# A change to a kernel

A Trainium2 kernel in raw Bass. Each change is traced through the code before it is run; then its result is given, and at the end why.

## The inputs

From the reference program:

~~~python
D_MODEL = 1024
BATCH = 1
SEQ = 256
DEPTH = 2
N_MIXERS = 4
GROUP_WIDTH = D_MODEL // N_MIXERS
HEADS = 4
HEAD_DIM = GROUP_WIDTH // HEADS
CONV_WIDTH = 3
SGU_CHUNK = 128
GLA_KEY_DIM = HEAD_DIM // 2
GLA_GATE_RANK = 16
GLA_GATE_NORMALIZER = 16.0
LA_CHUNK = 16
D_FF = 2816
N_EXPERTS = 8
TOP_K = 2
D_FF_EXPERT = 3584
N_MOD = 6
N_DENSE_LAYERS = (DEPTH + 1) // 2
N_MOE_LAYERS = DEPTH // 2
EPS = 1e-6
PROJ_SIZES = (
    GROUP_WIDTH, GROUP_WIDTH, GROUP_WIDTH,
    GROUP_WIDTH, GROUP_WIDTH,
    HEADS * GLA_KEY_DIM, HEADS * GLA_KEY_DIM, GROUP_WIDTH,
    GLA_GATE_RANK, GROUP_WIDTH,
    GROUP_WIDTH, GROUP_WIDTH, GROUP_WIDTH, GROUP_WIDTH,
)
IN_PROJ_WIDTH = sum(PROJ_SIZES)
N_EVEN = (DEPTH + 1) // 2
N_ODD = DEPTH // 2
RMS_EPS = 1e-6
GDN_HEADS = 4
GDN_DK = 128
GDN_DV = 128
GDN_QK_W = GDN_HEADS * GDN_DK
GDN_V_W = GDN_HEADS * GDN_DV
GDN_CONV = 4
GDN_CHUNK = 64
POOL_WINDOWS = (2, 4, 8, 16)
POOL_GROUPS = len(POOL_WINDOWS)
POOL_GROUP_W = 128
ATT_DH = 128
def setup_inputs(seed=0):
    out = dict(first_inputs(seed))
    for name, value in second_inputs(seed + 1).items():
        if name != "x":
            out[name + "_2"] = value
    return out
def setup_inputs(seed=0):
    import zlib
    import numpy as np
    out = dict(_drawn_inputs(seed))
    spreads = {}
    factors = {'norm_mix_g': 2.978,
     'norm_ffn_g': 3.814,
     'final_norm_g': 2.713,
     'sgu_norm_g': 8.0,
     'sgu_b': 8.0,
     'gla_b_gate': 6.918,
     'gla_norm_g': 8.0,
     'hgrn_lower_bounds': 5.284,
     'hgrn_norm_g': 8.0,
     'ada_b_2': 3.76,
     'norm_mix_2': 8.0,
     'norm_ffn_2': 6.972,
     'gdn_norm_2': 8.0,
     'pool_scale_2': 2.834,
     'att_q_norm_2': 8.0,
     'att_k_norm_2': 21.583,
     'ffn_conv_b_2': 26.535}
    for name, (base, spread) in spreads.items():
        noise = np.random.default_rng([zlib.crc32(name.encode()), seed]).standard_normal(out[name].shape)
        drawn = base * np.exp(spread * noise) if base else spread * noise
        out[name] = jnp.asarray(drawn.astype(out[name].dtype))
    for name, factor in factors.items():
        out[name] = (out[name] * factor).astype(out[name].dtype)
    return out
~~~

## The kernel

This version passes the check below. Parts that the changes do not touch are left out, as marked.

~~~python
from contextlib import ExitStack
import concourse.bass as bass
import numpy as np
from concourse import mybir
F32 = mybir.dt.float32
F32R = mybir.dt.float32r
ALU = mybir.AluOpType
ACT = mybir.ActivationFunctionType
AX = mybir.AxisListType.X
P = 128
D = 1024
KD = D // P
T = 256
NT = T // P
EPS = 1e-6
SLOT = 2048
COLS = 256
RING = 6
MODS = 6 * KD
MOD_SLOTS = MODS * P // COLS
MOD_LEAD = 2 * KD * P // COLS
MOD_GROUP = 3
MOD_WIDE = SLOT
MOD_BLOCKS = MODS * P // MOD_WIDE
D_FF = 2816
D_FFE = 3584
EXPERTS = 8
DENSE_CHUNKS = D_FF // COLS
EXPERT_CHUNKS = D_FFE // COLS
# ... lines 30 to 35 left out
ATT_GROUPS = 3
# ... lines 37 to 46 left out
class Steps:
    def __init__(self, sem, names):
        self.sem, self.names, self.count = sem, names.split(), 0
    def step(self, name):
        assert self.names[self.count % len(self.names)] == name, (name, self.names[self.count % len(self.names)])
        self.count += 1
        return self.sem, 1
    def at(self, name, use):
        return self.sem, use * len(self.names) + self.names.index(name) + 1
# ... lines 56 to 62 left out
    at, place = 0, {}
# ... lines 64 to 115 left out
    at, out = 0, {}
# ... lines 117 to 120 left out
def build_program(nc, x_in, params_in, consts_in, stream_in, out, plan=PLAN):
# ... lines 122 to 126 left out
    with ExitStack() as ctx:
        def sb(name, shape):
            return ctx.enter_context(nc.sbuf_tensor(name, shape, F32))
        def sem(name):
            return ctx.enter_context(nc.semaphore(name))
        def steps(name, names):
            return Steps(sem(name), names)
        work_n = 16888
        down_high = ctx.enter_context(nc.sbuf_tensor("down_high", [P, D], F32R))
# ... lines 136 to 153 left out
        flag = ctx.enter_context(nc.sbuf_tensor("flag", [P, 1], mybir.dt.int32))
# ... lines 155 to 164 left out
        def bank(i, a=0, b=512):
            return banks[i][:, a:b] if i < 6 else pair[:, 512 * (i - 6) + a:512 * (i - 6) + b]
        def const(name):
            a, n = const_at[name]
            return consts[:, a:a + n]
# ... lines 170 to 174 left out
        def take(n):
            taken[0] += n
            assert taken[0] <= work_n, taken[0]
            return work[:, taken[0] - n:taken[0]]
# ... lines 179 to 207 left out
        used = [taken[0]]
        taken[0] = 0
        logits = take(NT * 8).rearrange("p (t e) -> p t e", t=NT)
        rk_gt = take(64).rearrange("p (a b) -> p a b", a=8)
        rk_eq = take(64).rearrange("p (a b) -> p a b", a=8)
        rank = take(NT * 8).rearrange("p (t e) -> p t e", t=NT)
        top = take(NT)
# ... lines 215 to 227 stand in the diff
        up_high = [rounded["hT"][:, :, :].rearrange("p k t -> p (k t)"), pflat_r[:, 2560:2560 + SLOT]]
        expert_out = pflat[:, 1024:2048]
        pick = pflat[:, 2048:2048 + NT * P].rearrange("p (t m) -> p t m", t=NT)
        put_back = pflat[:, 2304:2304 + T]
        taken[0] = 0
        qkv = take(12 * T).rearrange("p (n t) -> p n t", n=12)
# ... lines 234 to 237 left out
        spread = take(2 * 8 * P).rearrange("p (a n m) -> p a n m", a=2, n=8)
# ... lines 239 to 248 left out
        X = pflat[:, 0:1024].rearrange("p (t n) -> p t n", t=NT)
# ... lines 250 to 271 left out
        mod_ring = work[:, mod_at:mod_at + MOD_GROUP * SLOT].rearrange("p (b n) -> p b n", b=MOD_GROUP)
        mod_acc = work[:, work_n - MODS * P:work_n].rearrange("p (b n) -> p b n", b=MOD_BLOCKS)
# ... lines 274 to 280 left out
        weights_here = [sem(f"weights_here{i}") for i in range(RING)]
        weights_used = sem("weights_used")
        x_here, params_here, consts_here, stored = sem("x_here"), sem("params_here"), sem("consts_here"), sem("stored")
        cond_act = steps("cond_act", "cond")
        mod_here = [sem(f"mod_here{b}") for b in range(MOD_GROUP)]
        lead_here = [sem(f"lead_here{k}") for k in range(KD)]
        mod_part = sem("mod_part")
        mod_zero = steps("mod_zero", "zero")
# ... lines 289 to 292 left out
        ffn_out = sem("ffn_out")
# ... lines 294 to 297 left out
        ffn_half = sem("ffn_half")
        high_act = steps("high_act", "h")
        low_pool = steps("low_pool", "h")
        split_high = sem("split_high")
        split_low = sem("split_low")
        ffn_mid = sem("ffn_mid")
        ffn_silu = sem("ffn_silu")
        ffn_hid = sem("ffn_hid")
        ffn_conv = sem("ffn_conv")
        zero_pool = steps("zero_pool", "zero")
        lb_vec = steps("lb_vec", "max d sum inv lb om")
        lb_act = steps("lb_act", "exp")
# ... lines 310 to 313 left out
        hgrn_vec = steps("hgrn_vec", "add sig f key run dist ku")
        v_pool = steps("v_pool", "vg0 vg1 vh0 vh1")
        la_pe = steps("la_pe", " ".join(f"{n}{m}" for m in "gh" for n in ("tr", "sa", "sb", "u0", "u1", "o", "ms")))
        la_act = steps("la_act", " ".join(f"{n}{m}" for m in "gh" for n in ("ku", "osq", "root")))
        la_vec = steps("la_vec", " ".join(f"{n}{m}" for m in "gh" for n in (
            ["sa", "sb"] + [f"st{c}" for c in range(1, NCH)] + ["rn", "on", "y"])))
        sgu_pool = steps("sgu_pool", "w")
        sgu_act = steps("sgu_act", "sq root")
# ... lines 322 to 331 stand in the diff
            passes.append(dict(
# ... lines 333 to 338 stand in the diff
                tokens=sem(f"moe_tokens{r}"),
                up_high=sem(f"moe_up_high{r}"),
                up_low=sem(f"moe_up_low{r}"),
                down_high=sem(f"moe_down_high{r}"),
                down_low=sem(f"moe_down_low{r}"),
                hid_low=sem(f"moe_hid_low{r}"),
                silu=sem(f"moe_silu{r}"),
                hid=sem(f"moe_hid{r}"),
                turned=sem(f"moe_turned{r}"),
                hid_t=sem(f"moe_hid_t{r}"),
                outs=sem(f"moe_outs{r}"),
                scattered=sem(f"moe_scattered{r}"),
                added=sem(f"moe_added{r}")))
# ... lines 352 to 376 left out
        SPLITS = 2 * (DENSE_CHUNKS - 1)
# ... lines 378 to 405 left out
        def cond_of(m):
            return cond[:, 0 if plan[m].startswith("first") else 1, :]
# ... lines 408 to 441 left out
        def is_first(e, c=0):
            return isinstance(e, int) and e == 0 and c in (0, 1)
        def is_last(e, c=EXPERT_CHUNKS - 1):
            return isinstance(e, int) and e == EXPERTS - 1 and c == EXPERT_CHUNKS - 1
        def more_tokens(eng):
            eng.wait_ge(*moe_vec.at("flag", 0))
# ... lines 448 to 493 left out
        def _(pool):
            def first_mixers(l):
# ... lines 496 to 501 left out
                else:
                    pool.wait_ge(mod_part, KD)
                for buf in (gq, gqe, hq, hqe):
                    last = pool.memset(buf, 0.0)
                last.then_inc(*zero_pool.step("zero"))
# ... lines 507 to 524 left out
            def even_mixers(n):
# ... lines 526 to 550 left out
                last.then_inc(*gdn_pool.step("ident"))
            def feed_forward(n):
                first, before = place[f"ffn{n}"] + 2, dense_before[n] * SPLITS
# ... lines 554 to 556 left out
                def low(r, q):
                    at = (first + r // 2 * 3 + r % 2) % RING
                    pool.wait_ge(split_high, q + (before + 1))
                    pool.tensor_tensor(ring_r[:, at, :], ring[:, at, :], f32(w_high[r]), ALU.subtract)\
                        .then_inc(split_low, 1)
# ... lines 562 to 572 left out
        def _(act):
# ... lines 574 to 582 left out
            act.activation(lbw[:, 1:3, :], lbw[:, 1:3, :], ACT.Exp).then_inc(*lb_act.step("exp"))
            def norm(n, which):
# ... lines 585 to 591 left out
                act.wait_ge(*norm_pe.at("sum", u))
# ... lines 593 to 601 left out
            def load_modulation(m, group, blocks=range(MOD_GROUP)):
                act.wait_ge(mod_part, group * MOD_GROUP + (parts_before(m) - MOD_GROUP + blocks[-1] + 1))
# ... lines 604 to 620 left out
            def first_mixers(l):
                n = firsts[l]
                act.wait_ge(*glow_pe.at("glow", l))
                act.activation(glow[0:16, :], bank(4, 0, T)[0:16, :], ACT.Copy).then_inc(*gla_act.step("glow"))
# ... lines 625 to 652 left out
                for m in "gh":
                    w = 2 * P if m == "g" else 4 * P
                    act.wait_ge(*la_pe.at("tr" + m, l))
                    act.activation(ku_tok[:, 0:w], bank(5, 0, w), ACT.Copy).then_inc(*la_act.step("ku" + m))
# ... lines 657 to 660 left out
                       .then_inc(*la_act.step("root" + m))
            def router(n):
                act.wait_ge(*moe_pe.at("turned", 0))
                for b in range(4):
                    last = act.activation(h_tok[:, b // 2, b % 2 * 512:b % 2 * 512 + 512], bank(b), ACT.Copy)
                last.then_inc(*moe_act.step("turned"))
                act.wait_ge(*moe_vec.at("neg", 0))
# ... lines 668 to 680 stand in the diff
                    act.wait_ge(m["gathered"], e + 1)
                    for b in range(2):
                        act.activation(gathered_high[:, 4 * b:4 * b + 4, :],
                                       bank(6 + b).rearrange("p (k m) -> p k m", k=4), ACT.Copy)\
                           .then_inc(m["tokens_high"], 1)
                def high(half, s, e, i, free):
                    act.wait_ge(m["here"][(moe_first + s + half) % RING],
                                e * (16 * EXPERT_ROUNDS) + i * 16 + 16 * ((base + s + half) // RING + 1))
                    if free is not None:
                        act.wait_ge(m["used"], free + half)
                    act.activation(up_high[half], ring[:, (moe_first + s + half) % RING, :], ACT.Copy)\
# ... lines 692 to 704 left out
                def visit(e):
                    def step(i, u, c):
                        g = e * EXPERT_CHUNKS + i * 2 + u
                        if c in MOD_LOADS and r == 0 and next_layer < len(plan):
                            load_modulation(next_layer, e, [MOD_LOADS.index(c)])
                        two_on = not (isinstance(e, int) and e == EXPERTS - 1 and c in (EXPERT_CHUNKS - 2, EXPERT_CHUNKS - 1))
                        act.wait_ge(m["turned"], g + 1)
                        if not is_first(e, c):
                            act.wait_ge(m["used"], g * 3 + (base - 1))
                        act.activation(ff_hid_r[:, u, 0:P], bank(4 + u, 0, P), ACT.Copy)
# ... lines 715 to 720 stand in the diff
                            evacuate_tokens(e + 1)
                        if two_on:
                            high(1, 3 * u + 5, e, i, g * 3 + (base + 3))
                        if not is_last(e, c):
                            high_down(3 * u + (5 if is_last(e, c + 1 if isinstance(c, int) else 0) else 7), e, i,
                                      g * 3 + (base + 5))
                        if c == EXPERT_CHUNKS - 1:
                            act.wait_ge(m["used"], base + 3 * MOE_CHUNKS if is_last(e) else g * 3 + (base + 5))
                            if not is_first(e):
                                act.wait_ge(m["scattered"], 2 * e)
                            for b in range(2):
# ... lines 732 to 740 stand in the diff
                high_down(4, 0, 0, None)
                each_expert(act, visit)
            def even_mixers(n):
                act.wait_ge(*gdn_vec.at("aabs", 0))
                act.activation(beta.rearrange("p (t h) -> p t h", t=NT), ab[:, :, 0:4], ACT.Exp, scale=-1.0)
                act.activation(anex, param("gdn_a_log_2"), ACT.Exp)
# ... lines 747 to 774 left out
                for l in range(LEVELS):
                    for t in range(NT):
                        act.wait_ge(*gdn_pe.at(f"y{l}{t}", 0))
                        act.activation(Y[:, t, :], bank(t), ACT.Copy).then_inc(*gdn_act.step(f"y{l}{t}"))
                act.wait_ge(*gdn_pe.at("v0", 0))
                act.activation(vnew[:, 0, :], bank(0), ACT.Copy).then_inc(*gdn_act.step("vn0"))
                act.wait_ge(*gdn_pe.at("w", 0))
                act.activation(wTn, bank(1), ACT.Copy, scale=-1.0).then_inc(*gdn_act.step("w"))
                act.wait_ge(*gdn_pe.at("s1", 0))
                act.activation(S1, bank(2), ACT.Copy).then_inc(*gdn_act.step("S1"))
                act.wait_ge(*gdn_pe.at("v1", 0))
                act.activation(vnew[:, 1, :], bank(3), ACT.Copy).then_inc(*gdn_act.step("vn1"))
# ... lines 787 to 798 left out
            def odd_mixers(n):
                def unit_exp(u):
                    w = ATT_GROUPS * (u % 2 + 1) * P
                    act.wait_ge(*att_vec["neg"].at("neg", u))
                    if u >= 2:
                        act.wait_ge(*att_pe["turned"].at("turned", u - 2))
                    act.activation(prob[:, u % 2, 0:w], logit[:, u % 2, 0:w], ACT.Exp, bias=neg_q[:, u:u + 1],
                                   accum_out=sum_q[:, u:u + 1]).then_inc(*att_act["exp"].step("exp"))
                def unit_turned(u):
                    blocks = ATT_GROUPS * (u % 2 + 1)
                    act.wait_ge(*att_pe["turned"].at("turned", u))
# ... lines 810 to 817 left out
                    last.then_inc(*att_act["turned"].step("turned"))
# ... lines 819 to 852 left out
            def feed_forward(n, kind):
# ... lines 854 to 867 left out
                act.activation(h_high[:, :, :], hT[:, :, :], ACT.Copy).then_inc(*high_act.step("h"))
# ... lines 869 to 913 left out
        def _(pe):
            def mm(o, a, b, start=True, stop=True):
                return pe.matmul(o, lhsT=a, rhs=b, start=start, stop=stop, skip_group_check=True)
# ... lines 917 to 953 left out
            def norm(n, which):
# ... lines 955 to 958 left out
                last.then_inc(*norm_pe.step("sum"))
            def normed(n, which, k):
                pe.wait_ge(*shift_act.at(f"h{k}", 2 * n + which))
            def la(l, m, between):
# ... lines 963 to 989 left out
                for tt in range(NT):
# ... lines 991 to 993 left out
                    for b in range(4):
                        if m == "g":
                            last = mm(bank(b), ku_tok[:, tt * P:tt * P + P], v_chunks[:, b * 512:b * 512 + 512])
                        else:
                            f, half = b // 2, b % 2
# ... lines 999 to 1020 left out
                mm(bank(4), const("half_ones"), osq).then_inc(*la_pe.step("ms" + m))
# ... lines 1022 to 1050 left out
            def even_mixers(n):
# ... lines 1052 to 1060 left out
                pe.wait_ge(*gdn_vec.at("spread", 0))
# ... lines 1062 to 1092 left out
                pe.wait_ge(*gdn_pool.at("ident", 0))
# ... lines 1094 to 1138 left out
                mm(bank(5), const("ones"), gosq[:, 512:1024]).then_inc(*gdn_pe.step("ms"))
# ... lines 1140 to 1146 left out
            def odd_mixers(n):
                first = place[f"in{n}"]
                def mean_square(q):
# ... lines 1150 to 1152 left out
                    mm(bank(2), const("ones"), qsq[:, q % 2, :]).then_inc(*att_pe["ms"].step("ms"))
# ... lines 1154 to 1166 left out
                def turn(u):
                    pe.wait_ge(*att_vec["prob"].at("prob", u))
                    if u:
                        pe.wait_ge(*att_act["turned"].at("turned", u - 1))
# ... lines 1171 to 1173 left out
                    last.then_inc(*att_pe["turned"].step("turned"))
                def values_of(u):
                    hp, h, qt = u // 4, u // 2 % 2, u % 2
                    pe.wait_ge(*att_act["turned"].at("turned", u))
# ... lines 1178 to 1181 left out
                    blocks = ATT_GROUPS * (qt + 1)
# ... lines 1183 to 1212 left out
            def router(n):
# ... lines 1214 to 1219 left out
                last.then_inc(*moe_pe.step("logits"))
                for tt in range(NT):
                    for k in range(KD):
                        a = k % 4 * P
                        last = pe.transpose(bank(2 * tt + k // 4, a, a + P), hT[:, k, tt * P:tt * P + P],
                                            const("ident"))
                last.then_inc(*moe_pe.step("turned"))
# ... lines 1227 to 1245 stand in the diff
                    pe.wait_ge(m["picks"], e + 1)
                    if isinstance(e, int) and e == 0:
# ... lines 1248 to 1254 stand in the diff
                        for tt in range(NT):
                            last = mm(pair[:, k * P:k * P + P], h_tok[:, tt, k * P:k * P + P], pick[:, tt, :],
                                      tt == 0, tt == 1)
                    last.then_inc(m["gathered"], 1)
                def up(half, s, g, u):
                    pe.wait_ge(m["up_low"], 2 * g + (half + 1))
                    low, high = (w.rearrange("p (k n) -> p k n", k=4)
                                 for w in (ring_r[:, (moe_first + s + half) % RING, :], up_high[half]))
                    for k in range(4):
                        d = 4 * half + k
                        mm(bank(2 + u), gathered_high[:, d, :], high[:, k, :], half == 0 and k == 0, False)
                        mm(bank(2 + u), gathered_high[:, d, :], low[:, k, :], False, False)
                        last = mm(bank(2 + u), gathered_low[:, d, :], high[:, k, :], False, half == 1 and k == 3)
                    last.then_inc(m["used"], 1)
                def scatter(e, half):
                    if half == 0:
                        pe.wait_ge(m["outs"], e + 1)
                        pe.wait_ge(m["backs"], e + 1)
# ... lines 1273 to 1276 left out
                    for q in range(4):
                        d = 4 * half + q
                        last = mm(pair[:, q * T:q * T + T], expert_out[:, d * P:d * P + P], put_back)
                    last.then_inc(m["scattered"], 1)
                def visit(e):
                    def step(i, u, c):
                        g = e * EXPERT_CHUNKS + i * 2 + u
                        if c == EXPERT_CHUNKS - 2 and not is_last(e):
                            gather(e + 1)
                        if not is_last(e, c):
                            if c == EXPERT_CHUNKS - 1:
                                pe.wait_ge(m["tokens"], 2 * e + 3)
                            if not (is_first(e, c) and c == 0):
                                pe.wait_ge(m["hid"], g)
                            up(0, 3 * u + 2, g + 1, 1 - u)
# ... lines 1292 to 1300 stand in the diff
                                pe.wait_ge(m["tokens"], 2 * e + 4)
                            up(1, 3 * u + 2, g + 1, 1 - u)
                        s = 3 * u + (2 if is_last(e, c) else 4)
                        at = (moe_first + s) % RING
                        pe.wait_ge(m["down_low"], g + 1)
                        pe.wait_ge(m["hid_low"], g + 1)
                        if c == 0 and not is_first(e):
                            pe.wait_ge(m["outs"], e)
                        hid_high, hid_low = ff_hid_r[:, u, 0:P], ff_hid_r[:, 2 + u, 0:P]
                        for b in range(2):
                            high, low = down_high[:, b * 512:b * 512 + 512], ring_r[:, at, b * 512:b * 512 + 512]
                            mm(bank(b), hid_high, high, c == 0, False)
                            mm(bank(b), hid_high, low, False, False)
                            mm(bank(b), hid_low, high, False, False)
                        for b in range(2):
                            last = mm(bank(b), ff_hid[:, u, P:T], ring[:, at, D + b * 512:D + b * 512 + 512],
                                      False, c == EXPERT_CHUNKS - 1)
                        last.then_inc(m["used"], 1)
                        if c in (0, 1) and not is_first(e):
                            scatter(e - 1, c)
# ... lines 1321 to 1395 left out
            pe.wait_ge(mod_part, KD)
            sum_modulation(5, lead_acc, 0, 2 * KD).then_inc(*mod_lead_pe.step("s"))
            for n, kind in enumerate(plan):
                if n:
                    pe.wait_ge(mod_part, parts_before(n + 1))
# ... lines 1401 to 1424 left out
        def _(dve):
            def tt(o, a, b, op):
                return dve.tensor_tensor(o, a, b, op)
            def ts(o, a, s1, s2, op0, op1):
                return dve.tensor_scalar(o, a, s1, s2, op0, op1)
            def stt(o, a, s, b, op0, op1):
                return dve.scalar_tensor_tensor(o, a, s, b, op0, op1)
            def lead_parts():
                for k in range(KD):
                    dve.wait_ge(lead_here[k], 16)
                    if k == 0:
                        last = ts(lead_acc, lead_ring[:, 0, :], cond_of(0)[:, 0:1], None, ALU.mult, ALU.bypass)
                    else:
                        dve.wait_ge(mod_part, k)
                        last = stt(lead_acc, lead_ring[:, k, :], cond_of(0)[:, k:k + 1], lead_acc, ALU.mult, ALU.add)
                    last.then_inc(mod_part, 1)
# ... lines 1441 to 1450 stand in the diff
            def modulation_lead(m):
                a = m * MODS
                dve.wait_ge(*mod_lead_pe.at("s", m))
                tt(mod[:, a:a + 2 * KD], bank(5, 0, 2 * KD), param("b_mod")[:, a:a + 2 * KD], ALU.add)\
                    .then_inc(*mod_lead.step("m"))
            def modulation_rest(m):
# ... lines 1457 to 1461 left out
                tt(mod[:, a:b], bank(7, 0, b - a), param("b_mod")[:, a:b], ALU.add).then_inc(*mod_rest.step("m"))
# ... lines 1463 to 1480 left out
            def lower_bounds():
# ... lines 1482 to 1486 left out
                dve.wait_ge(*lb_act.at("exp", 0))
                tt(lbw[:, 3, :], lbw[:, 1, :], lbw[:, 2, :], ALU.add).then_inc(*lb_vec.step("sum"))
                dve.wait_ge(*lb_vec.at("sum", 0))
                dve.reciprocal(lbw[:, 4, :], lbw[:, 3, :]).then_inc(*lb_vec.step("inv"))
                dve.wait_ge(*lb_vec.at("inv", 0))
# ... lines 1492 to 1495 left out
                ts(lbs[:, 1, 1, :], lbs[:, 1, 0, :], -1.0, 1.0, ALU.mult, ALU.add).then_inc(*lb_vec.step("om"))
                dve.wait_ge(*lb_vec.at("om", 0))
            def running(vec, l, run, log, dist, w):
# ... lines 1499 to 1505 left out
                tt(d[1], c[:, :, LA - 1:LA].to_broadcast(shape), c, ALU.subtract).then_inc(*vec.step("dist"))
# ... lines 1507 to 1543 left out
            def first_mixers(l):
# ... lines 1545 to 1548 left out
                ts(gz, bank(5, 0, T), param("gla_b_gate", LAYER[plan[firsts[l]]], 2), None, ALU.add, ALU.bypass).then_inc(*gla_vec.step("z"))
                dve.wait_ge(*gla_vec.at("z", l))
                stt(gt, gz, -1.0, gz, ALU.mult, ALU.max).then_inc(*gla_vec.step("abs"))
                dve.wait_ge(*hgrn_act.at("e", l))
                ts(hz, hz, 1.0, None, ALU.add, ALU.bypass).then_inc(*hgrn_vec.step("add"))
                dve.wait_ge(*hgrn_vec.at("add", l))
# ... lines 1555 to 1561 left out
                ts(hkey, hf, -1.0, 1.0, ALU.mult, ALU.add).then_inc(*hgrn_vec.step("key"))
                dve.wait_ge(*gla_act.at("ln", l))
                stt(gz, gz, 0.0, gt, ALU.min, ALU.subtract).then_inc(*gla_vec.step("min"))
# ... lines 1565 to 1568 left out
                dve.wait_ge(*zero_pool.at("zero", l))
# ... lines 1570 to 1586 left out
                dve.tensor_reduce(sgu_s[:, 0:2], proj[:, SV, :, :], AX, ALU.add).then_inc(*sgu_vec.step("sum"))
                dve.wait_ge(*sgu_vec.at("sum", l))
                ts(sgu_s[:, 0:2], sgu_s[:, 0:2], 1.0 / T, None, ALU.mult, ALU.bypass).then_inc(*sgu_vec.step("mu"))
# ... lines 1590 to 1617 left out
                tt(cv.rearrange("p v (t i) -> p v t i", t=2), bank(6).rearrange("p (v t i) -> p v t i", v=2, t=2),
                   bias, ALU.add).then_inc(*sgu_vec.step("mix"))
# ... lines 1620 to 1623 left out
            def router(n):
                dve.wait_ge(*moe_pe.at("logits", 0))
                dve.tensor_copy(logits, bank(4, 0, 16).rearrange("p (t e) -> p t e", t=NT))\
                   .then_inc(*moe_vec.step("copy"))
                dve.wait_ge(*moe_vec.at("copy", 0))
                dve.tensor_reduce(top, logits, AX, ALU.max).then_inc(*moe_vec.step("max"))
                dve.wait_ge(*moe_vec.at("max", 0))
                ts(top, top, -1.0, None, ALU.mult, ALU.bypass).then_inc(*moe_vec.step("neg"))
                lower = const("lower_expert").rearrange("p (a b) -> p a b", a=8)
                for t in range(NT):
                    mine = logits[:, t, :].unsqueeze(2).to_broadcast([P, 8, 8])
                    other = logits[:, t, :].unsqueeze(1).to_broadcast([P, 8, 8])
                    tt(rk_gt, other, mine, ALU.is_gt).then_inc(*moe_vec.step(f"gt{t}"))
                    tt(rk_eq, other, mine, ALU.is_equal).then_inc(*moe_vec.step(f"eq{t}"))
                    dve.wait_ge(*moe_vec.at(f"eq{t}", 0))
                    tt(rk_eq, rk_eq, lower, ALU.mult).then_inc(*moe_vec.step(f"low{t}"))
                    dve.wait_ge(*moe_vec.at(f"low{t}", 0))
                    tt(rk_gt, rk_gt, rk_eq, ALU.add).then_inc(*moe_vec.step(f"sum{t}"))
                    dve.wait_ge(*moe_vec.at(f"sum{t}", 0))
                    dve.tensor_reduce(rank[:, t, :], rk_gt, AX, ALU.add).then_inc(*moe_vec.step(f"rk{t}"))
# ... lines 1644 to 1649 stand in the diff
                dve.tensor_reduce(den, comb, AX, ALU.add).then_inc(*moe_vec.step("den"))
                dve.wait_ge(*moe_vec.at("den", 0))
                dve.reciprocal(den, den).then_inc(*moe_vec.step("inv"))
# ... lines 1653 to 1671 stand in the diff
                def one_hot(e):
                    if not (isinstance(e, int) and e == 0):
                        dve.wait_ge(m["gathered"], e)
                    for t in range(NT):
                        last = ts(pick[:, t, :], column, spot[:, t, bass.ds(e, 1)], None,
                                  ALU.is_equal, ALU.bypass)
                    last.then_inc(m["picks"], 1)
                def low(half, s, g):
                    at = (moe_first + s + half) % RING
                    dve.wait_ge(m["up_high"], 2 * g + (half + 1))
                    tt(ring_r[:, at, :], ring[:, at, :], f32(up_high[half]), ALU.subtract).then_inc(m["up_low"], 1)
# ... lines 1683 to 1687 left out
                def hidden_low(g, u):
                    dve.wait_ge(m["hid_t"], g + 1)
                    tt(ff_hid_r[:, 2 + u, 0:P], bank(4 + u, 0, P), f32(ff_hid_r[:, u, 0:P]), ALU.subtract)\
                        .then_inc(m["hid_low"], 1)
# ... lines 1692 to 1696 left out
                def hidden(g, u, free):
                    dve.wait_ge(m["silu"], g + 1)
                    if not free:
                        dve.wait_ge(m["turned"], g - 1)
                    tt(ff_mid[:, u, :], bank(2 + u, T, 2 * T), ff_silu[:, u, :], ALU.mult).then_inc(m["hid"], 1)
                def add(e, half):
                    dve.wait_ge(m["scattered"], 2 * e + (1 + half))
# ... lines 1704 to 1708 left out
                def visit(e):
                    def step(i, u, c):
                        g = e * EXPERT_CHUNKS + i * 2 + u
                        two_on = not (isinstance(e, int) and e == EXPERTS - 1 and c in (EXPERT_CHUNKS - 2, EXPERT_CHUNKS - 1))
                        hidden_low(g, u)
                        if two_on:
                            low(0, 3 * u + 5, g + 2)
                        if not is_last(e, c):
                            hidden(g + 1, 1 - u, is_first(e, c) and c == 0)
                        if c == EXPERT_CHUNKS - 2 and not is_last(e):
                            tokens_low(e + 1)
                        if two_on:
                            low(1, 3 * u + 5, g + 2)
                        if not is_last(e, c):
                            low_down(3 * u + (5 if is_last(e, c + 1 if isinstance(c, int) else 0) else 7), g + 1)
                        if c in MOD_SUMS and r == 0 and next_layer < len(plan):
                            mod_parts(next_layer, e, [MOD_SUMS.index(c)])
                        if c in (0, 1) and not is_first(e):
                            add(e - 1, c)
# ... lines 1728 to 1750 stand in the diff
                add(EXPERTS - 1, 0)
                add(EXPERTS - 1, 1)
            def even_mixers(n):
                v = gdn_vec
                hh = [P, NT, HEADS]
                def th(a):
                    return a.rearrange("p (t h) -> p t h", t=NT)
# ... lines 1758 to 1762 left out
                tt(abt[:, :, 4:8], ab[:, :, 4:8], param("gdn_dt_bias_2").unsqueeze(1).to_broadcast(hh), ALU.add)\
                    .then_inc(*v.step("adt"))
                after("adt")
                stt(abt[:, :, 0:4], abt[:, :, 4:8], -1.0, abt[:, :, 4:8], ALU.mult, ALU.max).then_inc(*v.step("aabs"))
                dve.wait_ge(*gdn_act.at("e", 0))
                ts(beta, beta, 1.0, None, ALU.add, ALU.bypass).then_inc(*v.step("b1"))
# ... lines 1769 to 1771 left out
                stt(th(gdec), abt[:, :, 4:8], 0.0, abt[:, :, 0:4], ALU.max, ALU.add).then_inc(*v.step("sp"))
# ... lines 1773 to 1777 left out
                dve.tensor_copy(spread[:, 1, :, :], beta.unsqueeze(2).to_broadcast([P, 8, P]))\
                   .then_inc(*v.step("spread"))
# ... lines 1780 to 1790 left out
                tt(d3, d3, const("upto").unsqueeze(1).to_broadcast([P, 8, P]), ALU.mult).then_inc(*v.step("dm"))
# ... lines 1792 to 1830 left out
                dve.wait_ge(*gdn_pool.at("ident", 0))
                levels = const("levels").rearrange("p (l c) -> p l c", l=LEVELS)
                for l in range(LEVELS):
                    for t in range(NT):
                        after("lp1")
                        tt(MT[:, t, :].rearrange("p (h c) -> p h c", h=4), LT[:, t, :].rearrange("p (h c) -> p h c", h=4),
                           levels[:, l, :].unsqueeze(1).to_broadcast([P, 4, P]), ALU.mult).then_inc(*v.step(f"m{l}{t}"))
# ... lines 1838 to 1851 left out
            def odd_mixers(n):
# ... lines 1853 to 1865 left out
                def softmax(u, part):
# ... lines 1867 to 1879 left out
                    else:
                        dve.wait_ge(*att_act["exp"].at("exp", u))
                        dve.reciprocal(inv_q[:, u:u + 1], sum_q[:, u:u + 1]).then_inc(*att_vec["inv"].step("inv"))
                        dve.wait_ge(*att_vec["inv"].at("inv", u))
# ... lines 1884 to 1892 left out
            def out_update(n):
                g = mod_columns(n, 2)
                dve.wait_ge(*mod_rest.at("m", n))
                for s in range(4):
                    dve.wait_ge(weights_used, place[f"out{n}"] + s + 1)
                    for t in range(2):
                        d = 2 * s + t
                        stt(xT[:, d, :], bank(s, t * T, t * T + T), g[:, d:d + 1], xT[:, d, :],
                            ALU.mult, ALU.add).then_inc(*x_vec.step(f"x{d}"))
            def feed_forward(n, kind):
# ... lines 1903 to 1948 left out
                for d in range(KD):
                    if d < 6:
                        dve.wait_ge(ffn_out, 3 * sum(k != "first1" for k in plan[:n]) + d // 2 + 1)
                    else:
                        dve.wait_ge(weights_used, first + 3 * chunks)
                    stt(xT[:, d, :], bank(d // 2, d % 2 * T, d % 2 * T + T), g[:, d:d + 1], xT[:, d, :],
                        ALU.mult, ALU.add).then_inc(*x_vec.step(f"x{d}"))
# ... lines 1956 to 1959 left out
            for n, kind in enumerate(plan):
# ... lines 1961 to 1976 left out
                if kind == "first1":
# ... lines 1978 to 1981 left out
                    dve.wait_ge(passes[0]["added"], 2 * EXPERTS)
                    dve.tensor_copy(den, top).then_inc(x_vec.sem, KD)
# ... lines 1984 to 2008 left out
        at = place[f"in{n}"]
# ... lines 2010 to 2027 left out
        at = place[f"ffn{n}"]
# ... lines 2029 to 2049 left out
def lay_params(a, plan):
    def rows(v):
# ... lines 2052 to 2056 left out
    both = range(2)
# ... lines 2058 to 2101 left out
~~~

## The check

Each version is built for the chip and then run in the instruction-level simulator with its race detector on. The run must end, and the outputs must be finite and agree with the reference within bounds. A version can fail by a data race, a semaphore race, a deadlock, NaN or inf, wrong values, a read of memory that it has not written, or a refusal by the build. The simulator fills memory that was never written with NaN and refuses most reads of bytes that still belong to an earlier tile. The race detector takes semaphore waits and drains, with what follows from them, as order. Queue order serves between TensorE's matmuls and transposes, except in the row-tile case below; on another engine it does not order a compute instruction's write after an earlier compute instruction's read, whatever the distance. It also counts as data races, when nothing orders them, two engines on one PSUM bank and 32-partition quadrant, reads included; two matmuls from different row tiles of one tiling mode into one bank and quadrant; and two Pool instructions in which different Q7 cores both read or both write the same 16 partitions, the cores being counted from each operand's start partition. A wait on an engine's compute instruction covers its earlier compute instructions. Most reads of SBUF or PSUM bytes last written under another tensor's name are refused, padding included.

## Change 1, to the kernel above

~~~diff
--- before.py
+++ after.py
@@ -215,13 +215,10 @@
         den = take(NT)
         comb = take(NT * 8).rearrange("p (t e) -> p t e", t=NT)
         spot = take(NT * 8).rearrange("p (t e) -> p t e", t=NT)
-        comb_row = take(EXPERTS * T).rearrange("p (e t) -> p e t", e=EXPERTS)
-        spot_row = take(EXPERTS * T).rearrange("p (e t) -> p e t", e=EXPERTS)
-        column, partition = take(P), take(1)
+        column = take(P)
+        back_pick = take(NT * P).rearrange("p (t m) -> p t m", t=NT)
         most = take(1)
         moe_n = taken[0]
-        comb_b = take(EXPERTS * NT * P).rearrange("p (e t m) -> p e t m", e=EXPERTS, t=NT)
-        spot_b = take(EXPERTS * NT * P).rearrange("p (e t m) -> p e t m", e=EXPERTS, t=NT)
         h_tok = yT[:, :, :].rearrange("p k t -> p (k t)").rearrange("p (t d) -> p t d", t=NT)
         gathered_high = pflat_r[:, 0:KD * P].rearrange("p (k m) -> p k m", k=KD)
         gathered_low = pflat_r[:, 4608:4608 + KD * P].rearrange("p (k m) -> p k m", k=KD)
@@ -322,10 +319,10 @@
         sgu_vec = steps("sgu_vec", "sum mu d rs vn mix y")
         sgu_pe = steps("sgu_pe", "mix")
         conv_vec = steps("conv_vec", "cv c0 c1 c2 y")
-        moe_pe = steps("moe_pe", "logits turned spots rows")
-        moe_act = steps("moe_act", "turned exp rows")
+        moe_pe = steps("moe_pe", "logits turned spots")
+        moe_act = steps("moe_act", "turned exp")
         moe_vec = steps("moe_vec", "copy max neg " + " ".join(f"gt{t} eq{t} low{t} sum{t} rk{t}" for t in range(NT)) +
-                        " sel pick den inv w spots spot most flag spread")
+                        " sel spots spot most flag pick den inv w")
         again_here = [sem(f"again_here{i}") for i in range(RING)]
         passes = []
         for r, (here, used) in enumerate(((weights_here, weights_used), (again_here, sem("again_used")))):
@@ -333,6 +330,7 @@
                 here=here, used=used,
                 lower=steps(f"moe_lower{r}", "s"),
                 picks=sem(f"moe_picks{r}"),
+                back_picks=sem(f"moe_back_picks{r}"),
                 backs=sem(f"moe_backs{r}"),
                 gathered=sem(f"moe_gathered{r}"),
                 tokens_high=sem(f"moe_tokens_high{r}"),
@@ -668,13 +666,6 @@
                 for tt in range(NT):
                     last = act.activation(comb[:, tt, :], logits[:, tt, :], ACT.Exp, bias=top[:, tt:tt + 1])
                 last.then_inc(*moe_act.step("exp"))
-                act.wait_ge(*moe_pe.at("rows", 0))
-                for b in range(4):
-                    act.activation(comb_row[:, 2 * b:2 * b + 2, :], bank(b).rearrange("p (e t) -> p e t", e=2),
-                                   ACT.Copy)
-                    last = act.activation(spot_row[:, 2 * b:2 * b + 2, :],
-                                          bank(4 + b).rearrange("p (e t) -> p e t", e=2), ACT.Copy)
-                last.then_inc(*moe_act.step("rows"))
             def experts(r):
                 m, base, next_layer = passes[r], (moe_first, 0)[r], plan.index("first1") + 1
                 def evacuate_tokens(e):
@@ -715,6 +706,11 @@
                         act.activation(ff_hid[:, u, P:T], bank(4 + u, P, T), ACT.Copy).then_inc(m["hid_t"], 1)
                         if two_on:
                             high(0, 3 * u + 5, e, i, g * 3 + (base + 3))
+                        if c == EXPERT_CHUNKS - 1:
+                            if not is_first(e):
+                                act.wait_ge(m["scattered"], 2 * e)
+                            act.wait_ge(m["hid_low"], g + 1)
+                            act.activation(put_back, bank(4 + u, T, 2 * T), ACT.Copy).then_inc(m["backs"], 1)
                         if not is_last(e, c):
                             silu(g + 1, 1 - u, is_first(e, c) and c == 0, g * 3 + (base + 4))
                         if c == EXPERT_CHUNKS - 2 and not is_last(e):
@@ -732,9 +728,9 @@
                                 last = act.activation(expert_out[:, b * 512:b * 512 + 512], bank(b), ACT.Copy)
                             last.then_inc(m["outs"], 1)
                     every_chunk(step)
-                evacuate_tokens(0)
                 for half in range(2):
                     high(half, 0, 0, 0, None)
+                evacuate_tokens(0)
                 for half in range(2):
                     high(half, 2, 0, 0, base + 1)
                 silu(0, 0, True, base + 2)
@@ -1227,19 +1223,10 @@
                 pe.wait_ge(*moe_vec.at("sel", 0))
                 mm(bank(5, 0, 8), const("before"), rank[:, 0, :])
                 mm(bank(5, P, 2 * P), const("ones"), const("before"))
-                mm(bank(5, 24, 25), const("before"), const("ones")[:, 0:1])
                 for a, first in ((8, "before"), (16, "ones")):
                     mm(bank(5, a, a + 8), const("ones"), rank[:, 0, :], True, False)
                     last = mm(bank(5, a, a + 8), const(first), rank[:, 1, :], False, True)
                 last.then_inc(*moe_pe.step("spots"))
-                pe.wait_ge(*moe_vec.at("spread", 0))
-                pe.wait_ge(*moe_act.at("turned", 0))
-                for e in range(EXPERTS):
-                    for tt in range(NT):
-                        a = e % 2 * T + tt * P
-                        mm(bank(e // 2, a, a + P), comb_b[:, e, tt, :], const("ident"))
-                        last = mm(bank(4 + e // 2, a, a + P), spot_b[:, e, tt, :], const("ident"))
-                last.then_inc(*moe_pe.step("rows"))
             def experts(r):
                 m, base = passes[r], (moe_first, 0)[r]
                 def gather(e):
@@ -1248,7 +1235,7 @@
                         if r:
                             pe.wait_ge(passes[0]["added"], 2 * EXPERTS)
                         else:
-                            pe.wait_ge(*moe_act.at("rows", 0))
+                            pe.wait_ge(*moe_act.at("turned", 0))
                     elif not (isinstance(e, int) and e == 1):
                         pe.wait_ge(m["added"], 2 * e - 2)
                     for k in range(KD):
@@ -1292,9 +1279,16 @@
                         pe.wait_ge(m["hid"], g + 1)
                         if not is_first(e, c):
                             pe.wait_ge(m["hid_low"], g - 1)
+                        if c == 1 and not is_first(e):
+                            pe.wait_ge(m["backs"], e)
                         for j in range(2):
                             last = pe.transpose(bank(4 + u, j * P, j * P + P), ff_mid[:, u, j * P:j * P + P],
                                                 const("ident"))
+                        if c == EXPERT_CHUNKS - 1:
+                            pe.wait_ge(m["back_picks"], e + 1)
+                            for j in range(NT):
+                                last = pe.transpose(bank(4 + u, T + j * P, T + j * P + P), back_pick[:, j, :],
+                                                    const("ident"))
                         last.then_inc(m["turned"], 1)
                         if not is_last(e, c):
                             if c == EXPERT_CHUNKS - 1:
@@ -1441,10 +1435,14 @@
             def mod_start(m):
                 dve.memset(mod_acc, 0.0).then_inc(*mod_zero.step("zero"))
             def mod_parts(m, group, blocks):
-                if blocks[0] == 0:
-                    dve.wait_ge(*mod_zero.at("zero", m - 1))
+                if blocks[0] == 0 and plan[m - 1] != "first1":
+                    dve.wait_ge(*mod_zero.at("zero", sum(k != "first1" for k in plan[:m - 1])))
                 for b in blocks:
                     dve.wait_ge(mod_here[b], group * 16 + 16 * (KD * (m - 1) + 1))
+                    if isinstance(group, int) and group == 0:
+                        ts(mod_acc[:, b, :], mod_ring[:, b, :], cond_of(m)[:, 0:1], None, ALU.mult, ALU.bypass)\
+                            .then_inc(mod_part, 1)
+                        continue
                     dve.wait_ge(mod_part, group * MOD_GROUP + (parts_before(m) - MOD_GROUP + b + 1))
                     stt(mod_acc[:, b, :], mod_ring[:, b, :], cond_of(m)[:, bass.ds(group, 1)], mod_acc[:, b, :],
                         ALU.mult, ALU.add).then_inc(mod_part, 1)
@@ -1644,6 +1642,16 @@
                     dve.wait_ge(*moe_vec.at(f"rk{t}", 0))
                 ts(rank, rank, 2.0, None, ALU.is_lt, ALU.bypass).then_inc(*moe_vec.step("sel"))
                 dve.wait_ge(*moe_vec.at("sel", 0))
+                dve.wait_ge(*moe_pe.at("spots", 0))
+                dve.tensor_copy(column, bank(5, P, 2 * P))
+                stt(spot, bank(5, 0, 16).rearrange("p (t e) -> p t e", t=NT), 1.0, rank, ALU.add, ALU.mult)\
+                    .then_inc(*moe_vec.step("spots"))
+                dve.wait_ge(*moe_vec.at("spots", 0))
+                ts(spot, spot, -1.0, None, ALU.add, ALU.bypass).then_inc(*moe_vec.step("spot"))
+                dve.tensor_reduce(most, bank(5, 16, 24), AX, ALU.max).then_inc(*moe_vec.step("most"))
+                dve.wait_ge(*moe_vec.at("most", 0))
+                ts(flag[:, :], most, float(P), None, ALU.is_gt, ALU.bypass).then_inc(*moe_vec.step("flag"))
+            def combine_weights():
                 dve.wait_ge(*moe_act.at("exp", 0))
                 tt(comb, comb, rank, ALU.mult).then_inc(*moe_vec.step("pick"))
                 dve.wait_ge(*moe_vec.at("pick", 0))
@@ -1653,19 +1661,6 @@
                 dve.wait_ge(*moe_vec.at("inv", 0))
                 tt(comb, comb, den.unsqueeze(2).to_broadcast([P, NT, 8]), ALU.mult).then_inc(*moe_vec.step("w"))
                 dve.wait_ge(*moe_vec.at("w", 0))
-                dve.wait_ge(*moe_pe.at("spots", 0))
-                dve.tensor_copy(column, bank(5, P, 2 * P))
-                dve.tensor_copy(partition, bank(5, 24, 25))
-                stt(spot, bank(5, 0, 16).rearrange("p (t e) -> p t e", t=NT), 1.0, rank, ALU.add, ALU.mult)\
-                    .then_inc(*moe_vec.step("spots"))
-                dve.wait_ge(*moe_vec.at("spots", 0))
-                ts(spot, spot, -1.0, None, ALU.add, ALU.bypass).then_inc(*moe_vec.step("spot"))
-                dve.tensor_reduce(most, bank(5, 16, 24), AX, ALU.max).then_inc(*moe_vec.step("most"))
-                dve.wait_ge(*moe_vec.at("most", 0))
-                ts(flag[:, :], most, float(P), None, ALU.is_gt, ALU.bypass).then_inc(*moe_vec.step("flag"))
-                dve.tensor_copy(spot_b, spot.rearrange("p t e -> p e t").unsqueeze(3).to_broadcast([P, 8, NT, P]))
-                dve.tensor_copy(comb_b, comb.rearrange("p t e -> p e t").unsqueeze(3).to_broadcast([P, 8, NT, P]))\
-                   .then_inc(*moe_vec.step("spread"))
             def experts(r):
                 m, next_layer = passes[r], plan.index("first1") + 1
                 gate = mod_columns(plan.index("first1"), 5)
@@ -1728,23 +1723,24 @@
                         if c == 1:
                             if not is_last(e):
                                 one_hot(e + 1)
-                            stt(put_back, spot_row[:, bass.ds(e, 1), :].rearrange("p a t -> p (a t)"),
-                                partition, comb_row[:, bass.ds(e, 1), :].rearrange("p a t -> p (a t)"),
-                                ALU.is_equal, ALU.mult).then_inc(m["backs"], 1)
+                            if not is_first(e):
+                                dve.wait_ge(m["backs"], e)
+                            for t in range(NT):
+                                last = ts(back_pick[:, t, :], column, spot[:, t, bass.ds(e, 1)],
+                                          comb[:, t, bass.ds(e, 1)], ALU.is_equal, ALU.mult)
+                            last.then_inc(m["back_picks"], 1)
                     every_chunk(step)
                 if r:
-                    ts(spot, spot, -float(P), None, ALU.add, ALU.bypass)
-                    ts(spot_row, spot_row, -float(P), None, ALU.add, ALU.bypass).then_inc(*m["lower"].step("s"))
+                    ts(spot, spot, -float(P), None, ALU.add, ALU.bypass).then_inc(*m["lower"].step("s"))
                     dve.wait_ge(*m["lower"].at("s", 0))
-                else:
-                    dve.wait_ge(*moe_act.at("rows", 0))
-                    if next_layer < len(plan):
-                        mod_start(next_layer)
                 one_hot(0)
+                for half in range(2):
+                    low(half, 0, 0)
                 tokens_low(0)
-                for g in range(2):
-                    for half in range(2):
-                        low(half, 2 * g, g)
+                if not r:
+                    combine_weights()
+                for half in range(2):
+                    low(half, 2, 1)
                 hidden(0, 0, True)
                 low_down(4, 0)
                 each_expert(dve, visit)
~~~

### Trace

1. Hunks in order.
 - Layout: `comb_row`, `spot_row`, `partition`, `comb_b` and `spot_b` go; `back_pick` (256 columns) is added.
 - Steps: `rows`, `spread` go; `pick den inv w` move behind `flag`.
 - A semaphore `back_picks` per pass.
 - ACT router: row copies go.
 - ACT chunk 13: copies bank 5, columns 256:512, to `put_back` and increments `backs`.
 - ACT prologue: `high(half, 0, ...)` before `evacuate_tokens(0)`.
 - PE router: the `rows` block goes; `gather(0)` waits for `turned`.
 - PE chunks: two transposes of `back_pick` in chunk 13, a `backs` wait in chunk 1.
 - DVE `mod_parts`: group 0 overwrites, and the zero index changes.
 - DVE router: spots first; weights in `combine_weights`.
 - DVE experts: `back_pick` replaces `put_back` in chunk 1; the prologue is reordered and `mod_start` dropped.

2. Space and names. Net change to `moe_n` is 256 - 4096 - 1 columns, so it shrinks. `mod_at` is left out; whether it follows `moe_n` is not visible. `partition` and the row tensors have no remaining printed reader.

3. Step order. The router now issues `sel`, `spots`, `spot`, `most`, `flag`, and `combine_weights` issues `pick`, `den`, `inv`, `w`. That equals the new name list, so the assertion in `step` holds. `more_tokens` waits on `flag` by name. `moe_pe` is logits, turned, spots and `moe_act` is turned, exp: both match.

4. Are `column` and `spot` complete before `one_hot(0)`? The `column` copy has no increment, but the `spots` wait on the later `stt` covers it. The `spot` update precedes `most`, which is waited for. `rank` is read by `stt` after the `sel` wait. All three are settled.

5. Values. `pick[token, m]` is `column == spot`. `back_pick[token, m]` is that times `comb`, and its transpose at columns `t*128` gives `put_back[m, t*128 + token]`, which is what `spot_row == partition` times `comb_row` gave. Unselected tokens have spot (x+1)*0-1 = -1 and match nothing. Pass 1 lowers `spot` by 128. `comb` is finished: `combine_weights` ends with the `w` wait before any visit, and its start waits for `exp`.

6. Operands. The new `ts` takes one SBUF tensor and two [P, 1] fp32 scalars, of one dtype as the Trainium skill asks on scalar operands. Transposes write fp32 PSUM; ACT reads PSUM and writes SBUF. `put_back` is pflat 2304:2560, between `pick` (2048:2304) and `up_high[1]` (2560:4608).

7. Expert 0, chunk 13: u = 1, g = 13. DVE wrote `back_pick` in chunk 1, `back_picks` = 1. PE waits for 1, transposes into bank 5 columns 256:512 after the hidden ones at 0:256, and the last increments `turned` to 14. Each bank 5 column is written by a single transpose, so no sum is disturbed. ACT waits for 14.

8. Do ACT and DVE meet on bank 5? `hidden_low` reads bank 5 after `hid_t` 14, which follows ACT's first two reads. ACT then waits `hid_low` >= 14 before copying `put_back`. So the second ACT read follows the DVE read. That pair does not collide.

9. Does PE write bank 5 again too early? Chunk 0 of expert 1 uses bank 4. Chunk 1 (g = 15) uses bank 5 and waits `hid_low` 14 and the new `backs` >= 1. For expert 7 it waits `backs` >= 7. In pass 1, expert 0 has no such wait, but the post-loop scatter of pass 0, like every `scatter(e, 0)`, waits `backs` >= 8 on the same PE queue. Safe.

10. WAR on `put_back`: ACT for expert e waits `scattered` >= 2e, met by `scatter(e-1, 0)` and `scatter(e-1, 1)` in chunks 0 and 1 of e. For e = 3 that is 6. In pass 1 with e = 0, ACT's `turned` wait covers earlier PE instructions, scatters of pass 0 included. WAR on `back_pick`: DVE waits `backs` >= e, and ACT incremented it after `turned`. In pass 1, DVE already passed `hid_t` for pass 0's last chunk, which follows `turned`.

11. Deadlock? ACT in chunk 13 waits `hid_low` g+1. DVE runs `hidden_low(g, u)` first in its step, needing only `hid_t` g+1, already issued by ACT. DVE's chunk 12 tail needs `high_down` from ACT's chunk 12, earlier in ACT's queue. The `scattered` 2e wait needs PE chunks 0 and 1 of e, whose `outs` and `backs` come from expert e-1. PE's chunk 13 `back_picks` wait needs DVE chunk 1, whose own `backs` >= e comes from expert e-1. No cycle appears.

12. Scatter: `scatter(e-1, 0)` waits `outs` e and `backs` e. `backs` now arrives at chunk 13, ahead of `outs` in ACT's order. It closes.

13. ACT prologue. Does the early `high(0, ...)` overwrite `rounded["hT"]` while PE reads `hT`? If the two share bytes, PE's last printed router reads are the logits and the transposes; ACT waited `moe_pe` turned, which covers both. In pass 1 the wait through `gathered` is gone, but ACT's last chunk of pass 0 waits `used` at `base + 3 * MOE_CHUNKS`, covering all `up` reads. `up_high[1]` has mixer-phase users in pflat; `turned` depends on the finished residual and norm, which come after the mixers' outputs.

14. Prologue across engines: ACT high(0), high(1), tokens, high with `used` base+1 and base+2. DVE: `one_hot(0)`, low with `up_high` 1 and 2, `tokens_low(0)`, weights, low with `up_high` 3 and 4. PE gathers after `picks` 1, then does `up` of chunk 0 once the tokens and `up_low` exist. `up` supplies `used`. No engine waits on something behind its own wait.

15. `gather(0)` now needs only ACT `turned` and `picks`. `h_tok` is complete by the former. Banks 0-3 were read by ACT before `turned`. Banks 6-7 had earlier DVE use, for example `modulation_rest` on bank 7, and `picks` covers earlier DVE instructions.

16. `mod_parts`. In the MoE, group 0 writes all three 2048-column blocks by `ts`, so no memset is needed and no unwritten byte is read. Group 1, block b waits `mod_part` at parts_before + b + 1, exactly group 0's block b. It rests on e being the integer 0 in the first visit, as `is_first` does; `each_expert` is left out. Zero index: use m-1 is reduced by skipped first1 layers. If the plan is four layers with first1 second, m = 1 takes use 0, m = 3 takes use 1, and two memsets occur. Other callers of `mod_start` are left out. In a dense layer the update of a memset block is ordered by the zero wait.

17. In-place `spot` in pass 1: earlier reads by `back_pick` and `one_hot` are ordered through PE `turned`, ACT `hid_t` and DVE's wait, so the WAR is covered.

18. Weighing: no fault found in the printed lines. The riskiest new access is ACT's second read of bank 5 beside DVE's and before PE's rewrite; `act.wait_ge(m["hid_low"], g + 1)` and `pe.wait_ge(m["backs"], e)` close it. What remains uncertain is `mod_at` and any unseen use of `mod_zero`. The forecast is that it passes.

Verdict before the run: it passes the check (chance of passing: 83 in 100).

### Result

The version passed the check. It also gave the right result on a Trainium2 chip.

## Why change 1 passed

A near version failed with a data race:

~~~text
PsumBankConflict: PSUM bank conflict (core 0): DVE READ(bank5) and the earlier Activation READ(bank5) both use PSUM bank 5, partitions 0-31, and nothing orders them: the earlier instruction is Activation instruction #325 and engine DVE is only synchronized with Activation instructions through #324.
Prior Instruction I-1128 : ACT Activation out=[dt.float32@proj_set+2304:[[6144, 128], [1, 256]]] in=[dt.float32@bank5_set+256:[[512, 128], [1, 256]], 0, 1, 0] func=ActivationFunctionType.Copy  update:S[moe_backs0]++1
[cut]
~~~

From that version to this one:

~~~diff
--- before.py
+++ after.py
@@ -705,10 +705,11 @@
                         act.activation(ff_hid_r[:, u, 0:P], bank(4 + u, 0, P), ACT.Copy)
                         act.activation(ff_hid[:, u, P:T], bank(4 + u, P, T), ACT.Copy).then_inc(m["hid_t"], 1)
+                        if two_on:
+                            high(0, 3 * u + 5, e, i, g * 3 + (base + 3))
                         if c == EXPERT_CHUNKS - 1:
                             if not is_first(e):
                                 act.wait_ge(m["scattered"], 2 * e)
+                            act.wait_ge(m["hid_low"], g + 1)
                             act.activation(put_back, bank(4 + u, T, 2 * T), ACT.Copy).then_inc(m["backs"], 1)
-                        if two_on:
-                            high(0, 3 * u + 5, e, i, g * 3 + (base + 3))
                         if not is_last(e, c):
                             silu(g + 1, 1 - u, is_first(e, c) and c == 0, g * 3 + (base + 4))
~~~

The risky place is the last chunk of each expert. PE's transposes of `back_pick` put `put_back`'s source into columns 256:512 of the bank that holds the hidden transposes, bank 5 there since `u` is 1. ACT reads that bank, and DVE's `hidden_low` reads its first 128 columns.

`hid_t` is incremented before the `put_back` copy, so it lets DVE start without covering that copy. `act.wait_ge(m["hid_low"], g + 1)` sets an order: DVE's read completes and increments `hid_low`, then ACT copies. PE's next write to bank 5 waits for `hid_low` and, through `pe.wait_ge(m["backs"], e)`, for the copy.

The near version lacked the `hid_low` wait. Its message names Activation #325, the copy with `moe_backs0`, while DVE was synchronized only through #324, likely the `hid_t` copy; the only printed DVE read of bank 5 in the expert chunks is `hidden_low`. Moving `high(0, ...)` ahead does not itself order these reads; no run of that order without the wait is shown.

The deciding rule, in the check and the message, counts two engines' reads of one bank and quadrant as a conflict. The Trainium skill's PSUM page agrees, with `PSUM_COLLISION` measured for ScalarE and VectorE reads even at disjoint columns.

The trace in hindsight. The forecast was right. Step 8 decided it: the `hid_low` wait orders ACT's second read after DVE's. Step 9 closes PE's rewrite with `backs`, and step 11 shows that the added wait makes no cycle.



Step 2 left `mod_at` open. Step 9 used the post-loop scatter, step 13 the mixer users of `up_high[1]`, and step 16 `each_expert`, the plan and other `mod_start` callers; these rest on left-out lines. The pass settles, for the checked run, the doubts about `mod_at` and `mod_zero`. The right result on a chip was reported for this version; no chip run of the near version is shown.

To carry over. When a change packs a second result into a PSUM bank that two engines already read, check that every read of it by one engine is ordered with the other engine's reads, disjoint columns included. A semaphore incremented before the new read does not cover it.
